# A change to a kernel

A Trainium2 kernel in Tile. Each change is traced through the code before it is run; then its result is given, and at the end why.

## The inputs

From the reference program:

~~~python
D_MODEL = 1024
BATCH = 1
SEQ = 4096
DEPTH = 1
DEC_BATCH = 1
DEC_SEQ = 32
PAST_LEN = 4096
CHUNK = 64
WINDOW = 128
D_MIX = D_MODEL
ATTN_WIDTH = D_MIX // 2
GLA_WIDTH = D_MIX - ATTN_WIDTH
HEAD_DIM = 64
N_HEADS = ATTN_WIDTH // HEAD_DIM
N_KV_HEADS = 2
GQA_GROUP = N_HEADS // N_KV_HEADS
ROT_DIM = HEAD_DIM // 4
ROPE_THETA = 500000.0
GLA_HEADS = 4
GLA_DV = GLA_WIDTH // GLA_HEADS
GLA_DK = GLA_DV // 2
GLA_RANK = 16
GATE_TAU = 16.0
NORM_EPS = 1e-6
IN_SIZES = (N_HEADS * HEAD_DIM, N_KV_HEADS * HEAD_DIM, N_KV_HEADS * HEAD_DIM, ATTN_WIDTH,
            GLA_HEADS * GLA_DK, GLA_HEADS * GLA_DK, GLA_WIDTH, GLA_WIDTH, GLA_RANK)
D_IN = sum(IN_SIZES)
kernel_name = 'hymba_swa_sink_gla_streaming_step'
_drawn_inputs = setup_inputs
def setup_inputs(seed: int = 0) -> dict:
    key = jax.random.key(seed)
    ks = jax.random.split(key, 13)
    nrm = jax.random.normal
    f32 = jnp.float32
    return {
        'x_prompt': nrm(ks[0], (BATCH, SEQ, D_MODEL), f32),
        'x_sample': nrm(ks[1], (DEC_BATCH, DEC_SEQ, D_MODEL), f32),
        'cache_k': nrm(ks[2], (DEPTH, DEC_BATCH, WINDOW, N_KV_HEADS, HEAD_DIM), f32),
        'cache_v': nrm(ks[3], (DEPTH, DEC_BATCH, WINDOW, N_KV_HEADS, HEAD_DIM), f32),
        'state_gla': 0.5 * nrm(ks[4], (DEPTH, DEC_BATCH, GLA_HEADS, GLA_DK, GLA_DV), f32),
        'norm_pre_w': 1.0 + 0.01 * nrm(ks[5], (DEPTH, D_MODEL), f32),
        'w_in': nrm(ks[6], (DEPTH, D_MODEL, D_IN), f32) * (D_MODEL ** -0.5),
        'attn_sinks': 0.5 * nrm(ks[7], (DEPTH, N_HEADS), f32),
        'w_gk_up': nrm(ks[8], (DEPTH, GLA_RANK, GLA_HEADS * GLA_DK), f32) * (GLA_RANK ** -0.5),
        'b_gk': 0.1 * nrm(ks[9], (DEPTH, GLA_HEADS * GLA_DK), f32),
        'gla_norm_w': 1.0 + 0.01 * nrm(ks[10], (DEPTH, GLA_DV), f32),
        'w_out': nrm(ks[11], (DEPTH, D_MIX, D_MODEL), f32) * (D_MIX ** -0.5),
        'norm_post_w': 1.0 + 0.01 * nrm(ks[12], (DEPTH, D_MODEL), f32),
    }
def setup_inputs(seed=0):
    import zlib
    import numpy as np
    out = dict(_drawn_inputs(seed))
    spreads = {}
    factors = {'norm_pre_w': 3.659,
     'attn_sinks': 64.0,
     'gla_norm_w': 38.265,
     'norm_post_w': 46.317,
     'cache_k': 8.0,
     'cache_v': 8.0,
     'state_gla': 3.75}
    for name, (base, spread) in spreads.items():
        noise = np.random.default_rng([zlib.crc32(name.encode()), seed]).standard_normal(out[name].shape)
        drawn = base * np.exp(spread * noise) if base else spread * noise
        out[name] = __import__('jax').numpy.asarray(drawn.astype(out[name].dtype))
    for name, factor in factors.items():
        out[name] = (out[name] * factor).astype(out[name].dtype)
    return out
~~~

## The kernel

This version passes the check below. Parts that the changes do not touch are left out, as marked.

~~~python
from contextlib import ExitStack
import concourse.bass as bass
import concourse.tile as tile
from concourse import mybir
from concourse.masks import make_identity
from concourse._compat import with_exitstack
F32 = mybir.dt.float32
BF16 = mybir.dt.bfloat16
U8 = mybir.dt.uint8
F32R = mybir.dt.float32r
I32 = mybir.dt.int32
AF = mybir.ActivationFunctionType
# ... lines 13 to 15 left out
DRAM = bass.MemoryType.DRAM
P = 128
D = 1024
KC = D // P
SEQ = 4096
NS = 32
TB = 256
# ... lines 23 to 53 left out
):
    nc = tc.nc
    T = SEQ + NS
    NBLK = SEQ // TB
    LAST = NBLK - 1
    SB = NBLK // 2
    XB = TB + NS
    GC = 260
    wp = ctx.enter_context(tc.tile_pool(name="wp", bufs=1))
    cp = ctx.enter_context(tc.tile_pool(name="cp", bufs=1))
    xp = ctx.enter_context(tc.tile_pool(name="xp", bufs=16))
    sp = ctx.enter_context(tc.tile_pool(name="sp", bufs=3))
    ep = ctx.enter_context(tc.tile_pool(name="ep", bufs=1))
    dp = ctx.enter_context(tc.tile_pool(name="dp", bufs=1, space=DRAM))
    pm = ctx.enter_context(tc.tile_pool(name="pm", bufs=4, space=PSUM))
    pc = ctx.enter_context(tc.tile_pool(name="pc", bufs=4, space=PSUM))
    mixg_d = dp.tile([512, T], F32, name="mixg_d")
    mixa_d = dp.tile([512, T], F32, name="mixa_d")
# ... lines 72 to 78 stand in the diff
    xss_d = dp.tile([8, P, 2 * NS], F32, name="xss_d")
    COMBOS = ("V11", "V12", "S1", "S2", "S3", "V22", "S4")
    w_ = lambda name, *ks: [f"w{8 * COMBOS.index(name) + k}" for k in ks]
    k_ = lambda *ks: [f"k{k}" for k in ks]
    RINGS = {
        "raw1": k_(*range(6)), "T1": k_(6, 7, 8, 9), "out1": k_(*range(10, 17)), "gts": k_(17), "wu": k_(18),
        "raw": k_(0, 1, 2, 3), "vg": k_(6, 7, 8, 9, 11, 16) + w_("S3", 1, 3), "dec": k_(12, 13, 14, 15),
        "qk": k_(4, 5) + w_("S3", 4, 5), "ea": k_(10) + w_("S3", 0), "og": w_("S3", 6, 7),
        "rst": w_("S3", 2), "ats": w_("S4", 0, 1), "F": w_("S4", *range(2, 8)), "smp": w_("V22", *range(8)), "pre": w_("V22", 0, 1, 2, 3), "pre2": w_("V22", 4, 5, 6, 7),
# ... lines 88 to 94 stand in the diff
        i = turn[ring] = turn.get(ring, -1) + 1
        slot = RINGS[ring][i % len(RINGS[ring])]
        return wp.tile(shape, dt, name=name, tag=slot)
    def xt(shape, name, dt=F32R):
        return xp.tile(shape, dt, name=name, tag="x")
    def el_tile(i, shape, name, dt=F32):
        return ep.tile(shape, dt, name=name, tag=f"e{i}")
    def w_tile(slot, shape, name):
        return wp.tile(shape, F32R, name=name, tag=f"w{slot}")
    def mm_bank(name):
        return pm.tile([P, 512], F32, name=name, tag="mm")
    def ch_bank(name):
        return pc.tile([P, 512], F32, name=name, tag="ch")
    nc.scalar.preload_act_table_set("natural_log_exp_and_others")
    npre_sb = cp.tile([P, KC], F32, name="npre_sb")
    def rsqrt_mean(out, ssum, n, width, tag):
        rows, n_ = ssum.shape
        w_ = sp.tile([P, 4, width], F32, name=f"w_{tag}", tag=f"rw{width}", bufs=2)
        v, l, r0, q = [w_[:rows, j, :n_] for j in range(4)]
        nc.vector.tensor_scalar(v, ssum, 1.0 / n, EPS, op0=ALU.mult, op1=ALU.add)
        nc.scalar.activation(l, v, AF.Ln)
        nc.scalar.activation(r0, l, AF.Exp, scale=-0.5)
        nc.vector.tensor_tensor(q, r0, r0, op=ALU.mult)
        nc.vector.tensor_tensor(q, q, v, op=ALU.mult)
        nc.vector.tensor_scalar(q, q, -0.5, 1.5, op0=ALU.mult, op1=ALU.add)
        nc.vector.tensor_tensor(out, r0, q, op=ALU.mult)
# ... lines 121 to 123 left out
    def split_w(hi, lo, st, scale):
        nc.scalar.activation(hi, st, AF.Copy, scale=scale)
        nc.vector.scalar_tensor_tensor(lo, st, scale, hi.bitcast(F32), op0=ALU.mult, op1=ALU.subtract)
    W = {}
    def w_combo(name, k, n):
        base = 8 * COMBOS.index(name) + 2 * k
        W.setdefault(name, [None] * 4)[k] = hl = [w_tile(base + s, [P, n], f"{name}_{k}{'hl'[s]}") for s in range(2)]
        return hl
    def product(outs, name, x_, first):
        xh, xl = x_
        n = outs[0].shape[1]
        for j, o_ in enumerate(outs):
            for k in range(4):
                wh, wl = [t_[:, j * n : j * n + n] for t_ in W[name][k]]
# ... lines 138 to 169 stand in the diff
        sub = lambda a, b, nm: (lambda t_: (nc.vector.tensor_tensor(t_, a, b, op=ALU.subtract), t_)[1])(sl(ring, [P, 4, P], nm))
        t_ = {"A11": A11, "A12": A12, "A22": A22}
        t_["T1"] = sub(A21, A11, "T1")
        t_["T2"] = sub(A22, t_["T1"], "T2")
        t_["T3"] = sub(A22, A21, "T3")
        t_["T4"] = sub(A12, t_["T2"], "T4")
        for nm in order:
            hl = out[nm] = [xt([P, 4, P], nm + s) for s in "hl"]
            split(*hl, t_[nm], nc.gpsimd)
        return out
    ORDER = ("A11", "A12", "T2", "T3", "T1", "A22", "T4")
    def quarter(ring, src, t0):
        st = sl(ring, [P, 4, P], "xq")
        nc.sync.dma_start(st, src[:, t0 : t0 + P].rearrange("(c p) t -> p c t", p=P))
        return st
    def stacks(srcs, ring, slot):
        stk = el_tile(slot, [P, KC, P], "stk", F32R)
# ... lines 187 to 189 left out
        st = sl(ring, [P, KC, NS], "xs")
        for h in range(2):
            nc.sync.dma_start(st[:, 4 * h : 4 * h + 4], srcs[h][:, SEQ:T].rearrange("(c p) t -> p c t", p=P))
        split(stk[:, :, 0:NS], stk[:, :, NS : 2 * NS], st)
        d_ = sp.tile([P, 4, NS], F32, name="xd", tag="half", bufs=1)
# ... lines 195 to 197 left out
    def sample_rows(stk, std, ng, n):
        outs = {}
        for c_ in range(2):
            for j in range(ng):
                o_ = outs[c_, j] = mm_bank("pss")[:, :n]
                for k in range(KC):
                    x_ = std[:, k - 4] if c_ and k >= 4 else stk[:, k]
# ... lines 205 to 209 left out
    def unstack(z, tmp, o_):
        nc.scalar.copy(tmp, o_[NS : 2 * NS])
        nc.vector.tensor_tensor(z, o_[:NS], tmp, op=ALU.add)
    def w_rest(k, n, raw, sc, dst, eng):
        v11, v22, n2, v12 = raw
        nc.vector.scalar_tensor_tensor(n2, v11, sc(1, k), n2, op0=ALU.mult, op1=ALU.subtract)
        h, l = dst("S2", k)
        nc.scalar.activation(h, n2, AF.Copy, scale=-1.0)
        nc.vector.scalar_tensor_tensor(l, n2, -1.0, h.bitcast(F32), op0=ALU.mult, op1=ALU.subtract)
        yield
        nc.vector.tensor_tensor(v22, v22, n2, op=ALU.add)
        split(*dst("S3", k), v22, eng)
        yield
        nc.vector.scalar_tensor_tensor(v12, v12, sc(2, k), n2, op0=ALU.mult, op1=ALU.add)
        split(*dst("S4", k), v12, eng)
    def proj_T(ps, w_of, hs, ls, n):
        for k in range(KC):
            wh, wl = w_of(k)
            for i, (a, b) in enumerate(((wh, hs[k]), (wh, ls[k]), (wl, hs[k]))):
                nc.tensor.matmul(ps, a, b[:, :n], start=(k == 0 and i == 0), stop=(k == KC - 1 and i == 2))
            if k % 4 == 3:
                yield 12 * n / 2.4
    def proj_T2(ps, w_of, hs, ls):
        for k in range(KC):
            for j in range(2):
                wh, wl = w_of(k, j)
                for i, (a, b) in enumerate(((wh, hs[k]), (wh, ls[k]), (wl, hs[k]))):
                    nc.tensor.matmul(ps[:, j], a, b[:, :TB], start=(k == 0 and j == 0 and i == 0), stop=(k == KC - 1 and j == 1 and i == 2))
            if k % 2 == 1:
                yield 12 * TB / 2.4
    def row_scale(t0, n, dst):
        nc.sync.dma_start(dst[:, :n], rs_d[t0 : t0 + n].rearrange("t o -> o t").to_broadcast([P, n]))
    def silu_gate(x_, e):
        nc.scalar.activation(e, x_, AF.Exp, scale=-1.0)
        nc.scalar.activation(e, e, AF.Ln, bias=1.0)
# ... lines 245 to 268 stand in the diff
        def ld(i, j, k, slot_):
            kk = k + 4 * (j - 1)
            st = (ep if slot_[0] == "e" else wp).tile([P, 2, GC], F32, name="wst", tag=slot_)
            nc.sync.dma_start(st[:, :, :256], w_in[kk * P : kk * P + P, NA + 512 * i : NA + 512 * i + 512].rearrange("p (j n) -> p j n", j=2))
            nc.gpsimd.tensor_copy(st[:, :, 256:], lrs[:, kk, 8 * i - 8 : 8 * i].rearrange("p (j n) -> p j n", j=2))
            return st.rearrange("p j n -> p (j n)")
        sc = lambda j, k: npre_sb[:, k + 4 * j - 4 : k + 4 * j - 3]
        slot = lambda name, k, s_: f"w{8 * COMBOS.index(name) + 2 * k + s_}"
        raws = {}
        dst = lambda name, k: w_combo(name, k, 2 * GC)
        def std(k):
            sc1, sc2 = sc(1, k), sc(2, k)
            v11 = ld(1, 1, k, slot("S3", k, 0))
            v22 = ld(2, 2, k, slot("S4", k, 1))
            s1 = ld(2, 1, k, slot("S4", k, 0))
            split_w(*dst("V11", k), v11, sc1)
            nc.scalar.activation(v22, v22, AF.Copy, scale=sc2)
            nc.vector.scalar_tensor_tensor(s1, s1, sc1, v22, op0=ALU.mult, op1=ALU.add)
            split(*dst("S1", k), s1)
            split(*dst("V22", k), v22)
            raws[k] = (v11, v22, s1)
        def v12(k):
            raws[k] += (ld(1, 2, k, ("e0", "e1", "k17", "k18")[k]),)
            split_w(*dst("V12", k), raws[k][3], sc(2, k))
        V1["rest"] = lambda k: [None for _ in w_rest(k, 2 * GC, raws[k], sc, dst, None)]
        c = {}
        put = lambda nm, src, eng=None: c.update({nm: (lambda hl: (split(*hl, src, eng or nc.gpsimd), hl)[1])([xt([P, 4, P], nm + s) for s in "hl"])})
        h0, h1 = xT[0:512], xT[512:1024]
        A11 = quarter("raw1", h0, 0)
        nc.sync.dma_start(npre_sb, npre)
        nc.sync.dma_start(lrs, w_in[:, c0 + 1024 : c0 + 1040].rearrange("(c p) n -> p c n", p=P))
        put("A11", A11, nc.vector)
        A21 = quarter("raw1", h0, P)
# ... lines 302 to 305 left out
        A12 = quarter("raw1", h1, 0)
        A22 = quarter("raw1", h1, P)
        put("A12", A12)
        D1, D2 = [sl("T1", [P, 4, P], f"D{i}") for i in (1, 2)]
        nc.vector.tensor_tensor(D1, A12, A11, op=ALU.subtract)
        nc.vector.tensor_tensor(D2, A22, A21, op=ALU.subtract)
        put("A22", A22)
# ... lines 313 to 316 left out
        V1["s"] = stacks((h0, h1), "raw1", 2)
        c["blk"] = 0
        return c
    def load1(blk):
        t0 = blk * TB
        q = [[None, None], [None, None]]
        for kh in range(2):
            for t in range(2):
                q[t][kh] = quarter("raw1", xT[512 * kh : 512 * kh + 512], t0 + t * P)
        if blk == 1:
            c = {}
            for t in range(2):
                d_ = sl("T1", [P, 4, P], f"D{t}")
                nc.vector.tensor_tensor(d_, q[t][1], q[t][0], op=ALU.subtract)
                for nm, s_ in ((f"A{t + 1}1", q[t][0]), (f"A{t + 1}2", q[t][1]), (f"D{t + 1}", d_)):
                    c[nm] = [xt([P, 4, P], nm + s) for s in "hl"]
                    split(*c[nm], s_, nc.gpsimd)
        else:
            c = combos(q, "T1", ORDER)
        c["blk"] = blk
        return c
    def out1(c, nm, t):
# ... lines 339 to 347 stand in the diff
            nc.scalar.copy(out1(c, "11", 0)[:, j], c["Y"][j])
        elif what == "P2":
            o_ = c["c11"]
            nc.vector.tensor_tensor(o_[:, j], c["X"][j], o_[:, j], op=ALU.add)
            if j:
                store1(o_, P, t0, False)
        elif what == "P6":
            nc.scalar.copy(out1(c, "21", 0)[:, j], c["Y"][j])
        elif what == "P5":
            o_ = out1(c, "22", 1)
            nc.scalar.copy(o_[:, j], c["Y"][j])
            nc.vector.tensor_tensor(o_[:, j], c["Z"][j], o_[:, j], op=ALU.add)
            if j:
                store1(o_, P, t0 + P, True)
        elif what == "P3":
            o_ = out1(c, "12", 1)
# ... lines 364 to 370 stand in the diff
                store1(o_, P, t0, True)
    def plain1(c, order):
        outs = {}
        for t, c_, j, k in order:
            if (t, c_, j) not in outs:
                outs[t, c_, j] = (mm_bank if (len(outs) // 4) % 2 == 0 else ch_bank)("ps0")[:, :GC]
            a = c[f"A{t + 1}1" if k < 4 else f"D{t + 1}" if c_ else f"A{t + 1}2"]
            w = W[(("V11", "V12"), ("S1", "V22"))[c_][k // 4]][k % 4]
            for i, (s_, hl) in enumerate(((0, 0), (0, 1), (1, 0))):
                nc.tensor.matmul(outs[t, c_, j], a[s_][:, k % 4], w[hl][:, j * GC : j * GC + GC], start=(k == 0 and i == 0), stop=(k == KC - 1 and i == 2))
            yield 3 * GC / 2.4
# ... lines 382 to 385 left out
                else:
                    nc.scalar.copy(o_[:, j], outs[t, c_, j])
                if j:
                    store1(o_, P, c["blk"] * TB + t * P, c_ == 1)
    def proj1(blk, c):
        if blk < 2:
            tcj = [(t, c_, j) for t in range(2) for c_ in range(2) for j in range(2)]
            yield from plain1(c, [q_ + (k,) for k in range(KC) for q_ in tcj] if blk == 0 else [q_ + (k,) for q_ in tcj for k in range(KC)])
# ... lines 394 to 412 stand in the diff
            z = sl("out1", [P, 2, GC], "zs")
            for j in range(2):
# ... lines 415 to 421 stand in the diff
        make_identity(nc, ident)
        gnw_sb = cp.tile([P, 1], F32, name="gnw_sb")
        nc.sync.dma_start(gnw_sb, gnw)
        bgk_sb = cp.tile([P, 2], F32, name="bgk_sb")
        nc.sync.dma_start(bgk_sb, bgk)
        msk = cp.tile([P, P], U8, name="msk")
        mski = sl("raw1", [P, P], "mski", I32)
        nc.sync.dma_start(mski, causal)
        nc.gpsimd.tensor_copy(msk, mski)
        ones_c = cp.tile([P, 1], F32, name="ones_c")
        nc.vector.memset(ones_c, 1.0)
        sk = cp.tile([P, 4], F32, name="sk")
        for e_ in range(2):
            nc.sync.dma_start(sk[64 * e_ : 64 * e_ + 64], sinks[:, e_ * 4 : e_ * 4 + 4].to_broadcast([64, 4]))
        nsk = cp.tile([P, 4], F32, name="nsk")
        nc.vector.tensor_scalar(nsk, sk, -1.0, None, op0=ALU.mult)
        G.update(ident=ident, gnw=gnw_sb, bgk=bgk_sb, msk=msk, ones=ones_c, sk=sk, nsk=nsk)
    def gla_consts():
        rst2 = sl("rst", [P, 2, 256], "rst")
        rst = rst2[:, 0].bitcast(BF16)
        nc.gpsimd.memset(rst, 1.0)
        nc.gpsimd.memset(rst.rearrange("p (s t) -> p s t", t=64)[:, :, 0:1], 0.0)
        wus = sl("raw", [16, 256], "wus")
        nc.sync.dma_start(wus, wup)
        wu = sl("wu", [80, 256], "wu", F32R)
        nc.gpsimd.memset(wu.bitcast(F32), 0.0)
        nc.scalar.activation(wu[0:16], wus, AF.Copy)
        nc.vector.tensor_tensor(wu[32:48], wus, wu[0:16].bitcast(F32), op=ALU.subtract)
        nc.scalar.activation(wu[64:80], wus, AF.Copy)
        gts = sl("gts", [80, 2, TB], "gts", F32R)
        nc.gpsimd.memset(gts.bitcast(F32), 0.0)
        G.update(rst=rst, wu=wu, R2=rst2[:, 1], gts=[gts[:, i] for i in range(2)], nb=0, nt=0)
    def gla_state():
        ats = G["ats"] = [sl("ats", [P, 2, 2, P], f"ats{i}") for i in range(2)]
        for t_ in ats:
            nc.gpsimd.memset(t_, 0.0)
        G["p"] = sl("F", [P, 2, P], "S0p")
        nc.gpsimd.memset(G["p"], 0.0)
    def t_weights(key, slots, cols):
        w = W[key] = [None] * KC
        def part(k):
            st = sl("raw", [P, 512], "wst")
            nc.sync.dma_start(st, w_in[k * P : (k + 1) * P, cols : cols + 512])
            w[k] = [w_tile(s_, [P, 512], f"{key}{k}{'hl'[i]}") for i, s_ in enumerate(slots(k))]
# ... lines 466 to 471 left out
    def load2(blk):
        nt = XB if blk == SB else TB
        t0 = blk * TB
        hs, ls = [], []
        for h in range(4):
            src = xT[256 * h : 256 * h + 256].rearrange("(c p) t -> p c t", p=P)
            hl = [xt([P, 2, XB], "gx" + s) for s in "hl"]
            for a_, n, t1 in ((0, TB, t0), (TB, NS, SEQ))[: 2 if nt == XB else 1]:
# ... lines 480 to 482 left out
            for s_, t_ in enumerate(hl):
                t_ = t_.bitcast(F32)
                nc.sync.dma_start(xs_d[blk * 8 + 2 * h + s_].rearrange("p (c t) -> p c t", c=2), t_[:, :, :TB])
                if nt == XB:
                    nc.sync.dma_start(xss_d[2 * h + s_].rearrange("p (c t) -> p c t", c=2), t_[:, :, TB:])
            hs += [hl[0][:, c] for c in range(2)]
            ls += [hl[1][:, c] for c in range(2)]
        cs = []
# ... lines 491 to 504 stand in the diff
                    nc.gpsimd.memset(tv, 0.0)
                for t_, d_ in ((tv, vl_d), (tg, gl_d)):
                    nc.sync.dma_start(t_[:pt].rearrange("p j n -> p (j n)"), d_[t0 + i * P : t0 + i * P + pt])
                c["v"].append(tv)
                c["g"].append(tg[:pt])
            cs.append(c)
        return dict(hs=hs, ls=ls, cs=cs)
    def decay(c, wait=12500):
        key, n = c["key"], c["n"]
        ntl, pt = max(1, n // P), min(n, P)
        smp = key == "s"
        gt = G["gts"][G["nb"] % 2]
        G["nb"] += 1
        yield wait
# ... lines 519 to 528 stand in the diff
        yield 4000
        pu = ch_bank("psu").rearrange("p (c t) -> p c t", t=TB)
        ta, tb = [sp.tile([P, 2, NS], F32, name=nm + "s", tag=nm + "s", bufs=1) if smp else sl("dec", [P, 2, TB], nm) for nm in ("ta", "tb")]
        for j in range(2):
            nc.tensor.matmul(pu[:, j, :n], G["wu"][:, j * P : (j + 1) * P], gt[:, :n], start=True, stop=True)
        for j in range(2):
            nc.scalar.activation(ta[:, j], pu[:, j, :n], AF.Abs, bias=G["bgk"][:, j : j + 1])
            nc.vector.tensor_scalar(tb[:, j], pu[:, j, :n], G["bgk"][:, j : j + 1], 0.0, op0=ALU.add, op1=ALU.min)
        nc.scalar.activation(ta, ta, AF.Exp, scale=-1.0)
        nc.scalar.activation(ta, ta, AF.Ln, bias=1.0)
        nc.gpsimd.tensor_tensor(tb, tb, ta, op=ALU.subtract)
        cm = sp.tile([P, 2, 2], F32, name="cm", tag="cm", bufs=2)
        if n == TB:
            nc.vector.tensor_tensor_scan(ta.rearrange("p a t -> p (a t)"), G["rst"], tb.rearrange("p a t -> p (a t)"), 0.0, op0=ALU.mult, op1=ALU.add)
# ... lines 543 to 546 left out
        else:
            for j in range(2):
                nc.vector.tensor_tensor_scan(ta[:, j], G["rst"][:, 1 : 1 + n], tb[:, j], 0.0, op0=ALU.mult, op1=ALU.add)
            nc.vector.memset(cm, 0.0)
        fm = sp.tile([P, 2, 2], F32, name="fm", tag="fm", bufs=3)
# ... lines 552 to 554 left out
        el = sp.tile([P, 2, 2], F32, name="el", tag="el", bufs=3)
        for i in range(ntl):
            nc.vector.tensor_copy(el[:, :, i], tb[:, :, i * P + pt - 1])
        rb = c["R"].unsqueeze(1).to_broadcast([P, 2, n])
        nc.gpsimd.tensor_tensor(tb, tb, rb, op=ALU.mult)
        R2 = G["R2"][:, :n]
        nc.gpsimd.tensor_tensor(R2, c["R"], c["R"], op=ALU.mult)
        nc.gpsimd.tensor_tensor(ta, ta, R2.unsqueeze(1).to_broadcast([P, 2, n]), op=ALU.mult)
# ... lines 563 to 571 left out
    def mix(c):
        key, t0, n, qf, kf, fm, el = [c[k] for k in ("key", "t0", "n", "q", "k", "fm", "el")]
        ident = G["ident"]
        smp = key == "s"
        ntl, pt = max(1, n // P), min(n, P)
# ... lines 577 to 603 left out
        def outputs(i, at, kn):
# ... lines 605 to 617 left out
            po = [ch_bank("po")[:, :256].rearrange("p (a e) -> p a e", a=2) for _ in range(2)]
# ... lines 619 to 621 left out
            for p_ in range(2):
                for e_, r_ in enumerate(halves):
                    nc.tensor.matmul(po[e_][:pt, p_], qf[r_, p_, tw], Sm[r_, p_], start=False, stop=(p_ == 1), skip_group_check=True)
            og = sl("smp" if smp else "og", [P, 512], "og")[:pt]
            for e_ in range(2):
                nc.scalar.activation(og.rearrange("p (a b e) -> p b a e", a=2, b=2)[:, e_], po[e_][:pt], AF.Square)
            s4 = sp.tile([P, 4], F32, name="s4", tag="s4", bufs=2)[:pt]
            nc.vector.tensor_reduce(s4, og.rearrange("p (h e) -> p h e", h=4), axis=AX.X, op=ALU.add)
            rh = sp.tile([P, 4], F32, name="rh", tag="rh", bufs=2)[:pt]
            rsqrt_mean(rh, s4, P, 4, "h")
            nc.vector.tensor_scalar(rh, rh, c["rc"][:pt, i : i + 1], None, op0=ALU.mult)
            for h in range(4):
                nc.vector.scalar_tensor_tensor(og[:, h * P : (h + 1) * P], po[h % 2][:pt, h // 2], rh[:, h : h + 1],
                                               sg[:, h // 2, h % 2 * P : h % 2 * P + P], op0=ALU.mult, op1=ALU.mult)
            return og
        G["ne"] = G.get("ne", 0) + 1
        mx = sp.tile([P, 4, NS], F32, name="mxs", tag="half", bufs=1) if smp else el_tile(G["ne"] % 2, [P, 4, TB], "mxg")
        def mixT(i, og):
            px = ch_bank("px").rearrange("p (h t) -> p h t", t=P)
            for h in range(4):
                nc.tensor.transpose(px[:, h, :pt], og[:, h * P : (h + 1) * P], ident[:pt, :pt])
            nc.scalar.copy(mx[:, :, i * P : i * P + pt], px[:, :, :pt])
        yield 2500
        a0 = scores(0)
        yield 3000
        if ntl == 2:
            a1 = scores(1)
            yield 2600
        o0 = outputs(0, *a0)
# ... lines 651 to 659 stand in the diff
        if smp:
            nc.sync.dma_start(nss, G["s"])
        elif c["blk"] == LAST:
            nc.sync.dma_start(nsp, G["p"])
    def proj2(blk, ld):
        hs, ls, cs = ld["hs"], ld["ls"], ld["cs"]
        last = blk == SB
        if blk == 0:
            gla_state()
        if blk < LAST:
            for c in NXT["c"]["cs"]:
                launch("d" if c["key"] == "p" else "s", decay(c))
        def qk_tile(c, nm):
            if nm not in c:
                c[nm] = sp.tile([P, 2, NS], F32, name=nm + "s", tag=nm + "s", bufs=1) if c["key"] == "s" else sl("qk", [P, 2, TB], nm + "f")
            return c[nm]
        sgT = el_tile(2, [P, 4, TB], "sgT")
        sgs = sp.tile([P, 4, NS], F32, name="sgs", tag="sgs", bufs=1) if last else None
        def use_qk(nm, c2, src, c):
            m = src.shape[1]
            nc.vector.scalar_tensor_tensor(qk_tile(c, nm)[:, c2 : c2 + m], src, 0.125 if nm == "q" else 1.0,
                                           c["tb" if nm == "q" else "ta"][:, c2 : c2 + m], op0=ALU.mult, op1=ALU.mult)
        def use_g(j, src, c):
            m, n = src.shape[1], c["n"]
            xa = (sgs if c["key"] == "s" else sgT)[:, j : j + m, :n]
            nc.vector.tensor_tensor(xa, src, c["R"].unsqueeze(1).to_broadcast([P, m, n]), op=ALU.mult)
            e = sp.tile([P, 1, NS], F32, name="eas", tag="raws", bufs=2) if n < P else sl("ea", [P, 2, TB], "ea")[:, :m, :n]
            silu_gate(xa, e)
        groups = [("qk", 2 * j, lambda c2, src, c, nm=nm: use_qk(nm, c2, src, c)) for j, nm in enumerate("qk")]
        gates = [("ga", 2 * j, lambda c2, src, c, j=j: use_g(2 * j + c2, src, c)) for j in range(2)]
        for key, cc, use in gates + groups if blk == 0 else groups + gates:
            w = W[key]
            if last:
                for c2 in range(2):
                    ps = mm_bank("psb")
# ... lines 695 to 700 left out
            else:
                ps = mm_bank("psb").rearrange("p (c t) -> p c t", t=TB)
# ... lines 703 to 742 left out
    def proj3(blk, loaded):
        hs, ls = loaded
        last = blk == SB
        cs = [dict(key="p", t0=blk * TB, n=TB, off=0, blk=blk, q=[])]
# ... lines 747 to 799 left out
        def vtransp(c):
            n, smp = c["n"], c["key"] == "s"
            ntl, pt = max(1, n // P), min(n, P)
# ... lines 803 to 823 left out
        for pair in (kvs, *qs_):
            if last:
                for key, cc, use in pair:
                    w = W[key]
                    ps = mm_bank("psa")
# ... lines 829 to 831 left out
            else:
                w = W[pair[0][0]]
                ps = mm_bank("psa").rearrange("p (c t) -> p c t", t=TB)
# ... lines 835 to 849 left out
    def attn_chain(c):
        key, t0, n, blk, kb = c["key"], c["t0"], c["n"], c["blk"], c["kb"]
        ident, sk = G["ident"], G["sk"]
        smp = key == "s"
        ntl, nu, pt = max(1, n // P), min(2, (n + 63) // 64), min(n, P)
# ... lines 855 to 864 left out
        bank = lambda nm: (ch_bank if OUT["on"] else mm_bank)(nm)
# ... lines 866 to 870 left out
        def scores(i):
# ... lines 872 to 874 left out
            for u in range(nu):
                k0, nk, _, _ = parts(i, u)
# ... lines 877 to 896 left out
            for u in range(nu):
                _, nk, tile_, _ = parts(i, u)
# ... lines 899 to 905 left out
            for g in range(2):
                for b in range(2):
                    for u in range(nu):
                        _, nk, tile_, _ = parts(i, u)
# ... lines 910 to 916 left out
        def transp(i, pps):
# ... lines 918 to 921 left out
            for u in us + ["c"]:
                ps = bank("ppT").rearrange("p (g b t) -> p g b t", g=2, b=2)
# ... lines 924 to 984 left out
    OUT = dict(on=False)
    wo_d = dp.tile([len(COMBOS) * 8, P, 512], F32, name="wo_d")
    def weights4_make(k):
        done = []
        def ld(i, j):
            st = sl("pre", [P, 512], "wst")
            kk = k + 4 * (j - 1)
            nc.sync.dma_start(st, w_out[kk * P : kk * P + P, 512 * (i - 1) : 512 * i])
            return st
        def flush():
            for name, hl in done:
                for s_ in range(2):
                    nc.sync.dma_start(wo_d[8 * COMBOS.index(name) + 2 * k + s_], hl[s_].bitcast(F32))
            done.clear()
        def dst(name, k_):
            flush()
            hl = [sl("pre2", [P, 512], "wo", F32R) for _ in range(2)]
            done.append((name, hl))
            return hl
        v11, v22, s1 = ld(1, 1), ld(2, 2), ld(2, 1)
        split_w(*dst("V11", k), v11, 1.0)
        nc.scalar.activation(v22, v22, AF.Copy, scale=G["gnw"])
        yield
        nc.vector.tensor_tensor(s1, s1, v22, op=ALU.add)
        split(*dst("S1", k), s1)
        yield
        split(*dst("V22", k), v22)
        yield
        v12 = ld(1, 2)
        split_w(*dst("V12", k), v12, G["gnw"])
# ... lines 1015 to 1020 stand in the diff
                nc.sync.dma_start(t_.bitcast(F32), wo_d[8 * COMBOS.index(name) + 2 * k + s_])
        return [lambda k=k: part(k) for k in range(4)]
    def load_npw():
        npw = OUT["npw"] = el_tile(2, [P, D], "npw")
        nc.sync.dma_start(npw, npost.to_broadcast([P, D]))
    def load4(blk):
        t0 = blk * TB
        q = [[None, None], [None, None]]
        srcs = (mixa_d, mixg_d)
        for t, kh in ((0, 0), (0, 1), (1, 0), (1, 1)) if blk == 0 else ((0, 0), (1, 0), (1, 1), (0, 1)):
            q[t][kh] = quarter("raw4", srcs[kh], t0 + t * P)
        if blk == 0:
            c = {}
            for t in range(2):
                d_ = xt([P, 4, P], f"D{t}", F32)
                nc.vector.tensor_tensor(d_, q[t][1], q[t][0], op=ALU.subtract)
                for nm, s_ in ((f"A{t + 1}1", q[t][0]), (f"A{t + 1}2", q[t][1]), (f"D{t + 1}", d_)):
                    c[nm] = [xt([P, 4, P], nm + s) for s in "hl"]
                    split(*c[nm], s_, nc.gpsimd)
        else:
            c = combos(q, "T4", ORDER)
        c["blk"] = blk
        return c
    def post(cts, pt, r0):
        xo = [sl("xo4", [P, 512], "xo")[:pt] for _ in range(2)]
        for g in range(2):
            nc.sync.dma_start(xo[g], x[r0 : r0 + pt, 512 * g : 512 * g + 512])
        s2 = sp.tile([P, 2], F32, name="s2", tag="s2", bufs=2)[:pt]
        yw = []
# ... lines 1050 to 1056 stand in the diff
        nc.vector.tensor_tensor(sm, s2[:, 0:1], s2[:, 1:2], op=ALU.add)
        rp = sp.tile([P, 1], F32, name="rp", tag="rp", bufs=2)[:pt]
        rsqrt_mean(rp, sm, D, 1, "p")
        for g in range(2):
            nc.vector.scalar_tensor_tensor(xo[g], yw[g], rp, xo[g], op0=ALU.mult, op1=ALU.add)
# ... lines 1062 to 1068 stand in the diff
            nc.vector.tensor_tensor(c["c11"], c["X"][0], c["c11"], op=ALU.add)
        elif what == "P6":
            nc.scalar.copy(new("c21"), c["Y"][0])
        elif what == "P5":
            o_ = new("c22")
            nc.scalar.copy(o_, c["Y"][0])
# ... lines 1075 to 1081 stand in the diff
        if blk == 0:
            outs = {}
            for c_ in range(2):
                for t in range(2):
                    o_ = outs[t, c_] = mm_bank("ps0")
                    for h in range(2):
                        name = (("V11", "V12"), ("S1", "V22"))[c_][h]
                        a = c[f"A{t + 1}1" if h == 0 else f"D{t + 1}" if c_ else f"A{t + 1}2"]
                        for t_, _ in product([o_], name, a, h == 0):
                            yield t_
                    if c_ and t == 0:
                        OUT["s"] = stacks((mixa_d, mixg_d), "T4", 0)
# ... lines 1094 to 1112 stand in the diff
            phases.append((ld, pj, b))
            if b == (1 if pj is proj1 else 0) and pj_s is not None:
                phases.append((None, pj_s, None))
    with tc.manual_schedule(engines={mybir.EngineType.PE}):
        now = 0.0
        lanes = {"p": [], "s": [], "d": []}
        due = dict.fromkeys(lanes, 0.0)
        NXT = {}
        def launch(l_, ch):
            if not lanes[l_]:
                due[l_] = now
            lanes[l_].append(ch)
        def stage_due():
            ready = [l_ for l_ in lanes if lanes[l_] and due[l_] <= now]
            return min(ready, key=lambda l_: due[l_]) if ready else None
        def run_stage(l_):
            want = next(lanes[l_][0], None)
            if want is None:
                lanes[l_].pop(0)
            else:
# ... lines 1133 to 1138 stand in the diff
            todo, after, per = [], 0, 1
            if (pj, b) == (proj1, 0):
                todo, after = [], 0
            if (pj, b) == (proj1, 1):
# ... lines 1143 to 1151 stand in the diff
                todo, after, per = w3, 8, 2
            if (pj, b) == (proj3, LAST - 1):
                todo = weights4("V11") + weights4("V12")
            if (pj, b) == (proj3, LAST):
                todo, after = [load_npw] + weights4("S2"), 4
            if (pj, b) == (proj4, 0):
                todo, per = weights4("S3") + weights4("S4"), 4
            if ld is not None:
                later = [p for p in phases[s_ + 1 :] if p[0] is not None]
                NXT["c"] = later[0][0](later[0][2]) if later else None
            steps = 0
            fl = pj(b, cur)
            while True:
                l_ = stage_due()
                if l_ is not None:
                    run_stage(l_)
                    continue
                want = next(fl, None)
                if want is None:
# ... lines 1171 to 1173 left out
                for _ in range(per if steps > after else 0):
                    if todo and not (OUT["on"] and lanes["p"]):
                        (todo.pop(0) or int)()
            while todo:
                (todo.pop(0) or int)()
            if (pj, b) == (proj3, LAST):
                for part in weights4("S1") + weights4("V22"):
                    part()
                OUT["on"] = True
        while any(lanes.values()):
            l_ = min((l_ for l_ in lanes if lanes[l_]), key=lambda l_: due[l_])
            now = max(now, due[l_])
            run_stage(l_)
def _consts(np):
    T = SEQ + NS
# ... lines 1189 to 1256 left out
~~~

## The check

Each version is built for the chip and then run in the instruction-level simulator with its race detector on. The run must end, and the outputs must be finite and agree with the reference within bounds. A version can fail by a data race, a semaphore race, a deadlock, NaN or inf, wrong values, a read of memory that it has not written, or a refusal by the build. The simulator fills memory that was never written with NaN and refuses most reads of bytes that still belong to an earlier tile. Tile gives a tile its slot at its first write; tiles of one tag take their slots in the order in which the code first writes them, while other ready work may be reordered; a deadlock over slots is found when the kernel is built.

## Change 1, to the kernel above

~~~diff
--- before.py
+++ after.py
@@ -72,7 +72,6 @@
     rs_d = dp.tile([T, 1], F32, name="rs_d")
     vl_d = dp.tile([T, 2 * GC], F32, name="vl_d")
     gl_d = dp.tile([T, 2 * GC], F32, name="gl_d")
-    lr_d = dp.tile([T, 16], F32, name="lr_d")
     sg_d = dp.tile([NBLK, P, 4 * TB], F32, name="sg_d")
     sgs_d = dp.tile([P, 4 * NS], F32, name="sgs_d")
     xs_d = dp.tile([NBLK * 8, P, 2 * TB], F32, name="xs_d")
@@ -88,7 +87,7 @@
         "rs": k_(0, 1, 2, 3), "rows": k_(12, 13), "kb": k_(14, 15, 18), "vT": k_(4, 5), "q": k_(*range(6, 12)),
         "st3": k_(16, 17) + w_("S4", 7), "pp": w_("S3", *range(5)), "pT": w_("S3", 5, 6, 7) + w_("S4", 0, 1, 2),
         "v": w_("S4", 3, 4, 5), "vc": w_("S4", 6), "smp3": w_("V11", *range(7)),
-        "raw4": k_(10, 11, 18, 12, 0), "T4": k_(13, 1, 2), "c4": k_(3, 4, 7, 9, 14), "xo4": k_(16, 17, 5, 15, 8), "junk": k_(6),
+        "raw4": k_(10, 11, 18, 12, 0), "T4": k_(13, 1, 2), "c4": k_(3, 4, 7), "c11": k_(9, 14), "xo4": k_(16, 17, 5, 15, 8), "junk": k_(6),
     }
     turn = {}
     def sl(ring, shape, name, dt=F32):
@@ -138,32 +137,24 @@
                 for i, (a, b) in enumerate(((xh, wh), (xh, wl), (xl, wh))):
                     nc.tensor.matmul(o_, a[:, k], b, start=(first and k == 0 and i == 0), stop=(k == 3 and i == 2), skip_group_check=True)
             yield 12 * n / 2.4, j
-    def stage_a(c, ng, n, ev):
-        c["Y"] = [mm_bank("psY")[:, :n] for _ in range(ng)]
-        for t_, j in product(c["Y"], "V11", c["A11"], True):
-            ev(c, "P1", j)
+    def one_of_seven(c, what, ng, n, ev):
+        bank, name, x_, new = {"P1": ("Y", "V11", "A11", mm_bank), "P2": ("X", "V12", "A12", ch_bank), "P6": ("Y", "S2", "T2", None),
+                               "P7": ("Z", "S3", "T3", ch_bank), "P5": ("Y", "S1", "T1", None), "P3": ("Y", "S4", "A22", None),
+                               "P4": ("Z", "V22", "T4", None)}[what]
+        if new:
+            c[bank] = [new("ps" + bank)[:, :n] for _ in range(ng)]
+        for t_, j in product(c[bank], name, c[x_], new is not None):
+            ev(c, what, j)
             yield t_
-        c["X"] = [ch_bank("psX")[:, :n] for _ in range(ng)]
-        for t_, j in product(c["X"], "V12", c["A12"], True):
-            ev(c, "P2", j)
-            yield t_
-    def stage_b(c, ng, n, ev):
-        for t_, j in product(c["Y"], "S2", c["T2"], False):
-            ev(c, "P6", j)
-            yield t_
-        c["Z"] = [ch_bank("psZ")[:, :n] for _ in range(ng)]
-        for t_, j in product(c["Z"], "S3", c["T3"], True):
-            yield t_
-        for t_, j in product(c["Y"], "S1", c["T1"], False):
-            ev(c, "P5", j)
-            yield t_
-    def stage_c(c, ng, n, ev):
-        for t_, j in product(c["Y"], "S4", c["A22"], False):
-            ev(c, "P3", j)
-            yield t_
-        for t_, j in product(c["Z"], "V22", c["T4"], False):
-            ev(c, "P4", j)
-            yield t_
+    def strassen(c, nxt, ng, n, ev):
+        for what in ("P6", "P7", "N1", "P5", "N2", "P3", "P4"):
+            if what[0] == "P":
+                yield from one_of_seven(c, what, ng, n, ev)
+            elif nxt is not None:
+                yield from one_of_seven(nxt, "P" + what[1], ng, n, ev)
+    def first_two(c, ng, n, ev):
+        for what in ("P1", "P2"):
+            yield from one_of_seven(c, what, ng, n, ev)
     def combos(q, ring, order):
         (A11, A12), (A21, A22) = q
         out = {}
@@ -245,24 +236,27 @@
         nc.scalar.activation(e, e, AF.Exp, scale=-1.0)
         nc.gpsimd.tensor_tensor(x_, x_, e, op=ALU.mult)
     V1 = {}
+    rs_all = cp.tile([P, NBLK * TB // P + 1], F32, name="rs_all")
+    def norms(t0, ntl):
+        return rs_all[:, t0 // P : t0 // P + ntl]
     def norm_load(b):
         t0, n = (SEQ, NS) if b is None else (b * TB, TB)
         xns = []
         for i in range(max(1, n // P)):
-            V1["nx"] = V1.get("nx", 0) + 1
-            xns.append(el_tile(V1["nx"] % 2, [P, D], "xn")[: min(n, P)])
-            nc.sync.dma_start(xns[-1], x[t0 + i * P : t0 + i * P + min(n, P)])
+            for h in range(2):
+                xns.append(sl("raw1", [P, 512], "xn")[: min(n, P)])
+                nc.sync.dma_start(xns[-1], x[t0 + i * P : t0 + i * P + min(n, P), 512 * h : 512 * h + 512])
         V1["xn"] = (t0, xns)
     def norm_make():
         t0, xns = V1["xn"]
-        ntl, pt = len(xns), xns[0].shape[0]
-        ss = sp.tile([P, 2], F32, name="ss", tag="ss", bufs=2)
+        ntl, pt = len(xns) // 2, xns[0].shape[0]
+        ss = sp.tile([P, 3, 2], F32, name="ss", tag="ss", bufs=2)[:pt]
         for i, xn in enumerate(xns):
-            nc.scalar.activation(xn, xn, AF.Square, accum_out=ss[:pt, i : i + 1])
-        rs = sp.tile([P, 2], F32, name="rs", tag="rs", bufs=2)
-        rsqrt_mean(rs[:pt, :ntl], ss[:pt, :ntl], D, 2, "x")
-        for i in range(ntl):
-            nc.sync.dma_start(rs_d[t0 + i * P : t0 + i * P + pt], rs[:pt, i : i + 1])
+            nc.scalar.activation(xn, xn, AF.Square, accum_out=ss[:, i % 2, i // 2 : i // 2 + 1])
+        nc.vector.tensor_tensor(ss[:, 2, :ntl], ss[:, 0, :ntl], ss[:, 1, :ntl], op=ALU.add)
+        rs = norms(t0, ntl)[:pt]
+        rsqrt_mean(rs, ss[:, 2, :ntl], D, 2, "x")
+        nc.sync.dma_start(rs_d[t0 : t0 + ntl * pt].rearrange("(i p) o -> p (i o)", p=pt), rs)
     def start1():
         lrs = V1["lrs"] = sp.tile([P, KC, 16], F32, name="lrs", tag="sgs", bufs=1)
         c0 = NA + 512
@@ -339,9 +333,6 @@
         return c.setdefault("c" + nm, sl("out1", [P, 2, GC], "c" + nm)) if "c" + nm not in c else c["c" + nm]
     def store1(ct, pt, r0, gate):
         nc.sync.dma_start((gl_d if gate else vl_d)[r0 : r0 + pt], ct[:pt].rearrange("p j n -> p (j n)"))
-        lr = sp.tile([P, 2, 4], F32, name="lr", tag="lr", bufs=2)[:pt]
-        nc.gpsimd.tensor_copy(lr, ct[:pt, :, 256:])
-        nc.sync.dma_start(lr_d[r0 : r0 + pt, 8 if gate else 0 : 16 if gate else 8], lr.rearrange("p j n -> p (j n)"))
     def ev1(c, what, j):
         t0 = c["blk"] * TB
         if what == "P1":
@@ -364,7 +355,7 @@
             nc.scalar.copy(o_[:, j], c["Y"][j])
             if j:
                 store1(o_, P, t0 + P, False)
-        else:
+        elif what == "P4":
             o_ = c["c21"]
             nc.vector.tensor_tensor(o_[:, j], c["Z"][j], o_[:, j], op=ALU.add)
             if j:
@@ -394,19 +385,19 @@
             if blk:
                 norm_load(None)
             return
-        norms = {2: [0, 1], LAST: [LAST - 1, LAST]}.get(blk, [blk - 1])
-        norm_load(norms[0])
-        yield from stage_b(c, 2, GC, ev1)
-        if len(norms) > 1:
-            norm_make()
-            norm_load(norms[1])
-        if blk < LAST:
-            yield from stage_a(NXT["c"], 2, GC, ev1)
-        else:
-            gla_consts()
-            launch("d", decay(NXT["c"]["cs"][0], 0))
-        norm_make()
-        yield from stage_c(c, 2, GC, ev1)
+        todo = {2: [0, 1], LAST: [LAST - 1, LAST]}.get(blk, [blk - 1])
+        norm_load(todo[0])
+        for i, t_ in enumerate(strassen(c, NXT["c"] if blk < LAST else None, 2, GC, ev1)):
+            yield t_
+            if i == 4:
+                norm_make()
+                if len(todo) > 1:
+                    norm_load(todo[1])
+                if blk == LAST:
+                    gla_consts()
+                    launch("d", decay(NXT["c"]["cs"][0], 0))
+            if i == 9 and len(todo) > 1:
+                norm_make()
     def proj1_s(_, c):
         outs = yield from sample_rows(*V1["s"], 2, GC)
         for c_ in range(2):
@@ -415,7 +406,7 @@
                 unstack(z[:NS, j], sl("out1", [P, GC], "zt")[:NS], outs[c_, j])
             store1(z, NS, SEQ, c_ == 1)
         norm_make()
-        yield from stage_a(c, 2, GC, ev1)
+        yield from first_two(c, 2, GC, ev1)
     G = {}
     def consts():
         ident = cp.tile([P, P], F32, name="ident")
@@ -491,14 +482,10 @@
         for key, t0, n in [("p", t0, TB)] + ([("s", SEQ, NS)] if blk == SB else []):
             ntl, pt = max(1, n // P), min(n, P)
             ring = "vg" if key == "p" else "smp"
-            c = dict(key=key, t0=t0, n=n, blk=blk, v=[], g=[], gl=[])
+            c = dict(key=key, t0=t0, n=n, blk=blk, v=[], g=[])
             c["R"] = sp.tile([P, n], F32, name="R" + key, tag="R" + key, bufs=2 if key == "p" else 1)
             row_scale(t0, n, c["R"])
-            c["rc"] = sp.tile([P, 2], F32, name="rc", tag="rc", bufs=4)
-            for i in range(ntl):
-                nc.sync.dma_start(c["rc"][:pt, i : i + 1], rs_d[t0 + i * P : t0 + i * P + pt])
-                c["gl"].append(sp.tile([P, 16], F32, name="gl", tag="gl", bufs=4)[:pt])
-                nc.sync.dma_start(c["gl"][-1], lr_d[t0 + i * P : t0 + i * P + pt])
+            c["rc"] = norms(t0, ntl)
             for i in range(ntl):
                 tv, tg = [sl(ring, [P, 2, GC], nm) for nm in ("vf", "xg")]
                 if pt < P:
@@ -519,10 +506,14 @@
         pt_ = ch_bank("pgl")
         nrc = sp.tile([P, 2], F32, name="nrc", tag="nrc", bufs=2)
         nc.gpsimd.tensor_scalar(nrc[:pt, :ntl], c["rc"][:pt, :ntl], -1.0, None, op0=ALU.mult)
+        gls = []
         for i in range(ntl):
-            nc.gpsimd.tensor_scalar(c["gl"][i], c["gl"][i], c["rc"][:pt, i : i + 1], None, op0=ALU.mult)
+            gl = sp.tile([P, 2, 2, 4], F32, name="gl", tag="gl", bufs=4)[:pt]
+            for h, t_ in enumerate((c["v"][i], c["g"][i])):
+                nc.gpsimd.tensor_scalar(gl[:, h], t_[:pt, :, 256:], c["rc"][:pt, i : i + 1], None, op0=ALU.mult)
+            gls.append(gl.rearrange("p h j n -> p (h j n)"))
         for i in range(ntl):
-            nc.tensor.transpose(pt_[:16, i * P : i * P + pt], c["gl"][i], G["ident"][:pt, :pt])
+            nc.tensor.transpose(pt_[:16, i * P : i * P + pt], gls[i], G["ident"][:pt, :pt])
         nc.scalar.activation(gt[0:16, :n], pt_[:16, :n], AF.Copy)
         nc.scalar.activation(gt[32:48, :n], pt_[:16, :n], AF.Copy)
         nc.vector.tensor_tensor(gt[64:80, :n], pt_[:16, :n], gt[0:16, :n].bitcast(F32), op=ALU.subtract)
@@ -651,9 +642,9 @@
         yield 3400
         if ntl == 2:
             o1 = outputs(1, *a1)
-        yield 2600
+        yield 4600
         mixT(0, o0)
-        yield 2600
+        yield 3600
         if ntl == 2:
             mixT(1, o1)
         nc.sync.dma_start(mixg_d[:, t0 : t0 + n].rearrange("(c p) t -> p c t", p=P), mx[:, :, :n])
@@ -1015,6 +1006,7 @@
         yield
         yield from w_rest(k, 512, (v11, v22, s1, v12), lambda j, k_: G["gnw"] if j == 2 else 1.0, dst, None)
         flush()
+        yield
     def weights4(name):
         def part(k):
             for s_, t_ in enumerate(w_combo(name, k, 512)):
@@ -1050,7 +1042,8 @@
         for g, (ct, sb) in enumerate(cts):
             junk = sl("junk", [P, 512], "junk", BF16)[:pt]
             nc.scalar.activation(junk, ct[:pt], AF.Square, accum_out=s2[:, g : g + 1])
-            o_ = ct[:pt] if sb else sl("c4", [P, 512], "yw")[:pt]
+            o_ = ct if sb else sl(("c4", "c11")[g], [P, 512], "yw") if not cts[1][1] else el_tile(1, [P, 512], "yw")
+            o_ = o_[:pt]
             nc.vector.tensor_tensor(o_, ct[:pt], OUT["npw"][:pt, 512 * g : 512 * g + 512], op=ALU.mult)
             yw.append(o_)
         sm = sp.tile([P, 1], F32, name="sm", tag="sm", bufs=2)[:pt]
@@ -1062,7 +1055,7 @@
             nc.sync.dma_start(y[r0 : r0 + pt, 512 * g : 512 * g + 512], xo[g])
     def ev4(c, what, j):
         t0 = c["blk"] * TB
-        new = lambda nm: c.setdefault(nm, sl("c4", [P, 512], nm))
+        new = lambda nm: c.setdefault(nm, sl("c11" if nm == "c11" else "c4", [P, 512], nm))
         if what == "P1":
             nc.scalar.copy(new("c11"), c["Y"][0])
         elif what == "P2":
@@ -1075,7 +1068,7 @@
             nc.vector.tensor_tensor(o_, c["Z"][0], o_, op=ALU.add)
         elif what == "P3":
             post([(c["Y"][0], False), (c["c22"], True)], P, t0 + P)
-        else:
+        elif what == "P4":
             nc.vector.tensor_tensor(c["c21"], c["Z"][0], c["c21"], op=ALU.add)
             post([(c["c11"], True), (c["c21"], True)], P, t0)
     def proj4(blk, c):
@@ -1094,19 +1087,16 @@
                     if c_:
                         post([(outs[t, 0], False), (o_, False)], P, t * P)
         else:
-            yield from stage_b(c, 1, 512, ev4)
-            if blk < LAST:
-                yield from stage_a(NXT["c"], 1, 512, ev4)
-            yield from stage_c(c, 1, 512, ev4)
+            yield from strassen(c, NXT["c"], 1, 512, ev4)
     def proj4_s(_, c):
         outs = yield from sample_rows(*OUT["s"], 1, 512)
         cts = []
         for c_ in range(2):
-            z, tmp = [sl("c4", [P, 512], nm) for nm in ("zs", "zt")]
+            z, tmp = [sl(ring, [P, 512], nm) for ring, nm in (("c4", "zs"), ("c11", "zt"))]
             unstack(z[:NS], tmp[:NS], outs[c_, 0])
             cts.append((z, True))
         post(cts, NS, SEQ)
-        yield from stage_a(c, 1, 512, ev4)
+        yield from first_two(c, 1, 512, ev4)
     phases = []
     for ld, pj, pj_s in ((load1, proj1, proj1_s), (load2, proj2, None), (load3, proj3, None), (load4, proj4, proj4_s)):
         for b in range(NBLK):
@@ -1133,6 +1123,8 @@
                 due[l_] += want
         NXT["c"] = start1()
         consts()
+        gen = (None for k in range(4) for _ in weights4_make(k))
+        made = dict.fromkeys(range(1, 7), 4)
         wq_early, w3 = weights3()
         for s_, (ld, pj, b) in enumerate(phases):
             cur = NXT["c"]
@@ -1143,9 +1135,8 @@
                 todo = [t_ for k in range(4) for t_ in [None] * 7 + [lambda k=k: V1["rest"](k)]]
             if (pj, b) == (proj1, LAST):
                 todo, per = weights2(), 2
-            if pj is proj2 and 2 <= b < 6:
-                gen = weights4_make(b - 2)
-                todo, after = [lambda: next(gen, None)] * 9, 6
+            if pj is proj2 and b in made:
+                todo = ([None] * 3 + [lambda: next(gen, None)]) * made[b]
             if (pj, b) == (proj2, LAST - 1):
                 todo, after = wq_early, 4
             if (pj, b) == (proj2, LAST):
~~~

### Trace

1. Hunks in order.
 - `lr_d` is removed.
 - Ring `c4` shrinks to k3, k4, k7, and a new ring `c11` holds k9, k14.
 - `stage_a/b/c` become `one_of_seven`, `strassen` and `first_two` (banks `mm`, `ch`).
 - `rs_all` [128, 33] is added; `norm_load` moves from e0/e1 to ring `raw1`, in halves; `norm_make` is reworked.
 - `store1` loses its `lr` copy and `ev1` ends in `elif "P4"`.
 - `proj1` gets a step-counted schedule.
 - `load2` and `decay` build `gl` from the `v` and `g` tiles, and `rc` comes from `rs_all`.
 - Two waits in `mix` become 4600 and 3600.
 - `weights4_make` gains a final `yield`.
 - `post`, `ev4` and `proj4_s` change rings, and `proj4` calls `strassen`.
 - One shared `gen` and a table `made` replace the per-block generators.

2. `lr_d` and `gl`. Are the 16 low-rank columns the same ones? Formerly columns 0:8 came from the value tile's `[:, :, 256:]` (j by 4) and 8:16 from the gate tile. Now `gl[:, h]` takes `t_[:pt, :, 256:]` for h = 0 (`c["v"]`) and h = 1 (`c["g"]`), flattened `p (h j n)`: the same order. Both tiles are filled from `vl_d` and `gl_d` by `nc.sync.dma_start(t_[:pt]...)`. GpSimd reads SBUF only here, which it may do. Closed.

3. `strassen` and PSUM. In `product` the yield is outside the k loop, so with ng = 2 each product gives two steps. `mm`: Y of the current block (2 banks) and Y of the next from N1 (2 banks), four in all, and `bufs=4`. `ch`: Z (2) and the next X (2), four. The old X is read for the last time in P2's `ev`. `first` is `new is not None`: true for P1, P2 and P7, false for P6, P5, P3 and P4, the flags the removed functions used. The order P6, P5, P3 on Y is kept, as is P7 then P4 on Z. Does `ev(c, "P7", j)` now do something wrong? The final `else` became `elif what == "P4"` in both `ev1` and `ev4`, so P7 falls through. Closed.

4. `norm_make`. For a full block there are 4 halves: ntl = 2, and i = 0..3 write `ss[:, 0, 0]`, `ss[:, 1, 0]`, `ss[:, 0, 1]`, `ss[:, 1, 1]`. Row 2 is their sum, width 2. For the sample there are 2 halves, ntl = 1, pt = 32, and `rs_all[:32, 32:33]` is within 33 columns. The store views rows t0 + i·pt + p as (p, i), matching `rs`. The operands are legal.

5. When does each norm run? blk 2 handles [0, 1], blk 3 handles 2, and blk 15 handles [14, 15]. Is step i = 9 reached at blk 15, where N1 and N2 are absent? The products P6, P7, P5, P3, P4 give steps 0..9, so the body runs once at i = 9. At blk 2 there are 14 steps. The sample's norm is loaded at blk 1 and made in `proj1_s`. All 33 columns have a writer before `load2` needs them.

6. `raw1` for `xn`: k0..k5, six slots; `norm_load` takes 4, `load1` takes 4. Each xn tile is released by its own Square, which waits on nothing but its DMA. At blk 15 `weights2` uses ring `raw` on k0..k3 between two norm loads, but those tiles wait only on Squares, and Squares can be scheduled ahead on ScalarE, since only PE is under `manual_schedule`. The body of `weights2` is left out; no cycle shows in the printed lines.

7. Phase-4 rings. Per block `c4` is asked for `c21` (P6) and `c22` (P5) once each, and `c11` for P1. In P3 the call is `post([(Y, False), (c22, True)])`, so `cts[1][1]` is true and `yw` is on e1. At block 0 both entries are False, giving one `c4` and one `c11` tile per call. `proj4_s` takes `zs` from `c4` and `zt` from `c11`. N2 of the next block writes the next `c11`, allocated at N1, while the current one waits for P4: two slots, enough. Closed.

8. The weight preparation. How many `next` calls does `gen` need? `weights4_make(k)` yields as follows: after scaling `v22` (1), after `split(*dst("S1", k), s1)` (2), after `split(*dst("V22", k), v22)` (3), after `split_w(*dst("V12", k), ...)` (4, the context line of the hunk), two in `w_rest` (5, 6), and the added one after `flush()` (7). That is 7 per k and 28 for `for k in range(4)`. The generator expression gives one item per yield, so call 28 is the one that reaches the last `flush()`.

9. How many calls are made? `made = dict.fromkeys(range(1, 7), 4)` gives b = 1..6, six blocks with value 4. `todo = ([None] * 3 + [lambda: next(gen, None)]) * made[b]` holds 4 lambdas each. Leftovers are drained by `while todo`, so every lambda runs once: 6 · 4 = 24. The removed form gave each k its own generator and 9 calls, against 7 needed. Does another line advance `gen`? No printed line does; the omitted lines in the scheduling loop sit where the step's time is taken and are unchanged.

10. State after 24 calls. k = 0, 1, 2 use 21. Calls 22, 23, 24 bring k = 3 to its third yield: V11 and S1 have been flushed (each `dst` flushes the previous entry), V22 is computed but still in `done`, and V12, S2, S3, S4 have not been started. So for k = 3 the `wo_d` entries of V22, V12, S2, S3, S4 get no DMA write. For V12, index 1, they are 8 + 6 = 14 and 15.

11. Who reads them? During `(proj3, LAST - 1)`, `weights4("V11") + weights4("V12")` runs `part(3)`, which does `nc.sync.dma_start(t_.bitcast(F32), wo_d[8 * COMBOS.index(name) + 2 * k + s_])`: entries 14 and 15. Could an earlier write have covered them? `wo_d` is a DRAM tile of its own, written only in `flush()`, by the k it was made for. S2 is fetched at `(proj3, LAST)`, V22 after it, S3 and S4 in `proj4`; all have the same gap at k = 3.

12. What the gap does. The bytes hold the simulator's fill for unwritten memory, NaN. The DMA reads them for the V12 weight tile for k = 3, with which `proj4` block 0 multiplies for `c_ = 0`, h = 1, k = 3. Nothing waits on the missing work, because Tile orders a read only behind writes that exist, so no deadlock arises from it.

13. Remaining hunk: the longer `mix` waits only move lane stages, and with them the written order on PE, which is under `manual_schedule`; conflicting accesses are still ordered by dependency. No fault.

14. Weighing. The certain fault is the count of 24 calls against 28, the same on every schedule. The printed lines show no build refusal or slot cycle before it. It surfaces as NaN in never-written rows of `wo_d`. Whether the report names the unwritten read or the NaN is the one doubt; the memory is DRAM, in a tile that is otherwise written, with NaN as its fill, so the forecast is NaN.

Verdict before the run: it produces NaN or inf (chance of passing: 4 in 100).

### Result

The version produced NaN or inf.

~~~text
NonfiniteError: wo_d_90 has 65536 nan elements, 100%
~~~

## Trying a fix

Steps 8 to 12 found it. The tensor `wo_d_90` is the `wo_d` tile; 65536 elements, 100% NaN, are 128 x 512, one whole entry that no `flush()` wrote. The 24 calls must become at least 28, before `load2(SB)` takes the shared `V22` slots.

~~~diff
--- before.py
+++ after.py
@@ -1125,5 +1125,5 @@
         consts()
         gen = (None for k in range(4) for _ in weights4_make(k))
-        made = dict.fromkeys(range(1, 7), 4)
+        made = dict.fromkeys(range(1, 7), 5)
         wq_early, w3 = weights3()
         for s_, (ld, pj, b) in enumerate(phases):
~~~

Six blocks with 5 calls give 30. Call 28 runs the last `flush()`, so every `wo_d` entry is written, and the default of `next` absorbs two spare calls. All calls precede `load2(8)`, which is emitted in block 7, so `pre` and `pre2` do not follow `smp` into the `V22` slots. Slot counts are unchanged. The remaining risk is a second fault, in phase 4 or its rings, that the NaN hid. Chance of passing: 86 in 100.

The patched version passed the check.

The run confirms that 30 calls let every read of `wo_d` find written data in the simulator; the patched version was not run on a chip. It cures the fault and keeps the shared `gen`. "before `load2(SB)`" is a caution about slots, not shown to be needed: no run made calls in block 7. `range(7)` with value 4 also gives 28 calls; that was not run.

## Why change 1 failed

The rule that decides the case, stated in the check, is that memory must be written before it is read; `wo_d` is written only by `flush()`. Before the change, each `k` had its own generator and nine calls, and the seventh ran its last `flush()`. On a chip, too, no line would put the weights of k = 3 into the ten slabs (not run).

The trace in hindsight. Steps 8 to 11 decided the case, and they hold. Step 6 goes too far in saying that a Square waits on nothing but its DMA: its `accum_out` also needs one of the two slots of `ss`, which did no harm. Its words that the `raw` tiles wait only on Squares go too far as well: ring `raw` has four slots, so a later tile of the ring also waits for the last use of an earlier one. The result settles the doubt of step 14: the report names NaN in `wo_d`, not a refused read. Which slab it was, the message does not show. Step 6 rested on the left-out body of `weights2`, and step 9 on unprinted lines of the scheduling loop; the patched version shows neither to be a fault in the simulator.

To carry over. When separate generators become one generator drained by a fixed number of `next` calls, count every yield, delegated and newly added ones included, add one call where work follows the last `yield`, and compare the total with the calls made over all blocks.
